# A change to a kernel

A Trainium2 kernel in Tile. Each change is traced through the code before it is run; then its result is given, and at the end why.

## The inputs

From the reference program:

~~~python
D_MODEL = 2048
BATCH = 1
SEQ = 256
DEPTH = 1
DEC_BATCH = 1
DEC_SEQ = 32
PAST_LEN = 256
CHUNK = 64
Q_BLOCK = 128
HEAD_DIM = 128
SELF_WIDTH = 1536
DIFF_HEADS = SELF_WIDTH // (2 * HEAD_DIM)
DIFF_VDIM = 2 * HEAD_DIM
SB_HEADS = SELF_WIDTH // HEAD_DIM
MEM_HEADS = 4
MEM_WIDTH = MEM_HEADS * HEAD_DIM
MIX_WIDTH = SELF_WIDTH + MEM_WIDTH
N_MEM = 256
IN_WIDTH = 3 * SELF_WIDTH + MEM_WIDTH
N_BUCKETS = 32
MAX_DISTANCE = 128
PEER_HEADS = 8
PEER_QDIM = 256
N_KEYS = 128
N_EXPERTS = N_KEYS * N_KEYS
PEER_TOPK = 16
PEER_BLOCK = 256
N_MIXERS = 2
N_DIFF = (DEPTH + 1) // 2
ALPHA = (2 * DEPTH) ** 0.25
BETA = (8 * DEPTH) ** -0.25
LN_EPS = 1e-5
kernel_name = "hybrid_diffattn_stickbreak_peer_stream_step"
_drawn_inputs = setup_inputs
def setup_inputs(seed: int = 0) -> dict:
    key = jax.random.key(seed)
    ks = jax.random.split(key, 20)
    def nrm(k, shape, scale):
        return jax.random.normal(k, shape, jnp.float32) * scale
    return {
        "x_prompt": nrm(ks[0], (BATCH, SEQ, D_MODEL), 1.0),
        "x_sample": nrm(ks[1], (DEC_BATCH, DEC_SEQ, D_MODEL), 1.0),
        "cache_self_k": nrm(ks[2], (DEPTH, DEC_BATCH, PAST_LEN, SELF_WIDTH), 1.0),
        "cache_self_v": nrm(ks[3], (DEPTH, DEC_BATCH, PAST_LEN, SELF_WIDTH), 1.0),
        "cache_mem_k": nrm(ks[4], (DEPTH, DEC_BATCH, N_MEM, MEM_HEADS, HEAD_DIM), 1.0),
        "cache_mem_v": nrm(ks[5], (DEPTH, DEC_BATCH, N_MEM, MEM_HEADS, HEAD_DIM), 1.0),
        "mem_prompt": nrm(ks[6], (BATCH, N_MEM, D_MODEL), 1.0),
        "w_in": nrm(ks[7], (DEPTH, D_MODEL, IN_WIDTH), D_MODEL ** -0.5),
        "w_o": nrm(ks[8], (DEPTH, MIX_WIDTH, D_MODEL), BETA * MIX_WIDTH ** -0.5),
        "w_mem_k": nrm(ks[9], (DEPTH, D_MODEL, MEM_WIDTH), D_MODEL ** -0.5),
        "w_mem_v": nrm(ks[10], (DEPTH, D_MODEL, MEM_WIDTH), D_MODEL ** -0.5),
        "rel_bias_table": nrm(ks[11], (N_BUCKETS, DIFF_HEADS), 0.5),
        "diff_lambda": nrm(ks[12], (N_DIFF, 4, HEAD_DIM), 0.1),
        "diff_subln_g": 1.0 + nrm(ks[13], (N_DIFF, DIFF_VDIM), 0.02),
        "ln_g": 1.0 + nrm(ks[14], (DEPTH, 2, D_MODEL), 0.02),
        "ln_b": nrm(ks[15], (DEPTH, 2, D_MODEL), 0.02),
        "peer_w_q": nrm(ks[16], (DEPTH, D_MODEL, PEER_HEADS * PEER_QDIM), D_MODEL ** -0.5),
        "peer_sub_keys": nrm(ks[17], (DEPTH, PEER_HEADS, 2, N_KEYS, PEER_QDIM // 2), (PEER_QDIM // 2) ** -0.5),
        "peer_u": nrm(ks[18], (DEPTH, N_EXPERTS, D_MODEL), D_MODEL ** -0.5),
        "peer_v": nrm(ks[19], (DEPTH, N_EXPERTS, D_MODEL), BETA * PEER_HEADS ** -0.5),
    }
def setup_inputs(seed=0):
    import zlib
    import numpy as np
    out = dict(_drawn_inputs(seed))
    spreads = {}
    factors = {'diff_subln_g': 5.358, 'cache_mem_k': 4.225, 'cache_mem_v': 3.358}
    for name, (base, spread) in spreads.items():
        noise = np.random.default_rng([zlib.crc32(name.encode()), seed]).standard_normal(out[name].shape)
        drawn = base * np.exp(spread * noise) if base else spread * noise
        out[name] = __import__('jax').numpy.asarray(drawn.astype(out[name].dtype))
    for name, factor in factors.items():
        out[name] = (out[name] * factor).astype(out[name].dtype)
    return out
~~~

## The kernel

This version passes the check below. Parts that the changes do not touch are left out, as marked.

~~~python
from collections import deque
from contextlib import ExitStack
import concourse.bass as bass
import concourse.tile as tile
from concourse import mybir
from concourse._compat import with_exitstack
from concourse.masks import make_identity
F32 = mybir.dt.float32
F32R = mybir.dt.float32r
I32 = mybir.dt.int32
U32 = mybir.dt.uint32
AF = mybir.ActivationFunctionType
OP = mybir.AluOpType
AX = mybir.AxisListType
P = 128
D = 2048
DT = 16
NTOK = 288
ND = 224
NPROMPT = 256
NNEW = 32
SW = 1536
HEADS = 6
MEMH = 4
ALPHA = 2.0 ** 0.25
EPS = 1e-5
SCALE = 128.0 ** -0.5
LAM_INIT = 0.8 - 0.6
NEG = -1.0e30
NREL = 416
K = 16
NKEY = 128
SPLIT = 96
AHEAD = 2
RAW = 4
G0 = 64
GFIRST = 40
VEND = 226
URATE = 0.38
@with_exitstack
def tile_stream_step(ctx: ExitStack, tc, xT_d, xn_d, memT_d, ckT_d, cv_d, cmkT_d, cmv_d,
                     win_d, wo_d, wmk_d, wmv_d, rel_d, hot_d, lam_d, sub_d, lncol_d, lnrow_d,
                     wq_d, keys_d, ut_d, u_d, v_d,
                     y_o, kT_o, v_o, mkT_o, mv_o, dbg=None, stop=None):
    nc = tc.nc
    dbg = dbg or {}
    def dump(name, src):
        if name in dbg:
            nc.gpsimd.dma_start(dbg[name], src)
    const = ctx.enter_context(tc.tile_pool(name="const", bufs=1))
    strm = ctx.enter_context(tc.tile_pool(name="strm", bufs=3))
    psA = ctx.enter_context(tc.tile_pool(name="psA", bufs=4, space=bass.MemoryType.PSUM))
    psB = ctx.enter_context(tc.tile_pool(name="psB", bufs=4, space=bass.MemoryType.PSUM))
    dram = ctx.enter_context(tc.tile_pool(name="dram", bufs=1, space=bass.MemoryType.DRAM))
    ctx.enter_context(tc.manual_schedule())
    bank = [0]
    def num():
        bank[0] += 1
        return bank[0]
    def pa():
        return psA.tile([P, 512], F32, tag="a", name=f"pa{num()}")
    def pb():
        return psB.tile([P, 512], F32, tag="b", name=f"pb{num()}")
    def split_to(hi, lo, raw):
        nc.scalar.copy(hi, raw)
        nc.vector.tensor_sub(lo, raw, hi.bitcast(F32))
    keep = ctx.enter_context(tc.tile_pool(name="keep", bufs=1))
    x1g = keep.tile([P, D], F32, tag="x1g", name="x1g")
    e1T = keep.tile([P, ND], F32, tag="e1T", name="e1T")
    e2T = keep.tile([P, ND], F32, tag="e2T", name="e2T")
    gT = keep.tile([P, ND], F32, tag="gT", name="gT")
    ne1T = keep.tile([P, ND], F32, tag="ne1T", name="ne1T")
    ngT = keep.tile([P, ND], F32, tag="ngT", name="ngT")
    gidx = keep.tile([P, 2, 64], I32, tag="gidx", name="gidx")
    ggate = keep.tile([P, 64], F32, tag="ggate", name="ggate")
    gact = keep.tile([P, 2, 64], F32, tag="gact", name="gact")
    x1T_s = dram.tile([DT, P, ND], F32, tag="x1Ts", name="x1Ts")
    oTs = ExitStack()
    oTp = oTs.enter_context(tc.tile_pool(name="oTp", bufs=1, side="right"))
    oTh = oTp.tile([P, DT, NTOK], F32R, tag="oTh", name="oTh")
    oTl = oTp.tile([P, DT, NTOK], F32R, tag="oTl", name="oTl")
    xs = ExitStack()
    xp = xs.enter_context(tc.tile_pool(name="xp", bufs=1))
    xh = xp.tile([P, DT, NTOK], F32R, tag="xh", name="xh")
    xl = xp.tile([P, DT, NTOK], F32R, tag="xl", name="xl")
    mkT = xp.tile([P, MEMH, NPROMPT], F32, tag="mkT", name="mkT")
    mv = xp.tile([P, 2, 512], F32, tag="mv", name="mv")
    ms = ExitStack()
    memp = ms.enter_context(tc.tile_pool(name="memp", bufs=1, side="right"))
    memh = memp.tile([P, DT, NPROMPT], F32R, tag="memh", name="memh")
    meml = memp.tile([P, DT, NPROMPT], F32R, tag="meml", name="meml")
    def flat(t, a, b):
        return t[:, a:b].rearrange("p a b -> p (a b)")
    def mem_chunk(c):
        a, b = 4 * c, 4 * c + 4
        return flat(memT_d, a, b), 1024, flat(memh, a, b), flat(meml, a, b)
    def x_chunk(c):
        a, b = 3 * c, min(3 * c + 3, DT)
        return flat(xT_d, a, b), (b - a) * NTOK, flat(xh, a, b), flat(xl, a, b)
    def weight(src):
        return src, 1024, None, None
    M = [mem_chunk(c) for c in range(4)]
    X = [x_chunk(c) for c in range(6)]
    MK = [weight(wmk_d[h, half]) for h in range(MEMH) for half in range(2)]
    MV = [weight(wmv_d[u]) for u in range(8)]
    plan = [M[0], MK[0], M[1], M[2], MK[1], M[3], MK[2], MK[3], X[0], MK[4], MK[5], X[1], MK[6], X[2], MK[7], X[3],
            MV[0], X[4], MV[1], X[5]] + MV[2:]
    A1_TILES = []
    for h in range(HEADS):
        A1_TILES += [("v", h, c, 24 + 2 * h + c) for c in range(2)]
        A1_TILES += [("q", h, c, 2 * h + c) for c in range(2)]
        A1_TILES += [("k", h, c, 12 + 2 * h + c) for c in range(2)]
        if 1 <= h <= MEMH:
            A1_TILES.append(("m", h - 1, 0, 35 + h))
    plan += [weight(win_d[t, half]) for *_, t in A1_TILES for half in range(2)]
    plan += [weight(wo_d[c, half]) for half in range(2) for c in range(4)]
    plan += [weight(wo_d[c, half]) for c in range(4, DT) for half in range(2)]
    Q_TILES = [2 * (pr + 4 * r) + c for pr in range(4) for r in range(2) for c in range(2)]
    plan += [weight(wq_d[t, half]) for half in range(2) for t in Q_TILES[:2]]
    plan += [weight(wq_d[t, half]) for t in Q_TILES[2:] for half in range(2)]
    plan += [weight(ut_d[i, half]) for i in range(NKEY) for half in range(2)]
    plan += [weight(v_d[i * P:(i + 1) * P, half * 1024:(half + 1) * 1024]) for half in range(2) for i in range(NKEY)]
    loaded, parts = {}, {}
    at = {"load": 0, "split": 0, "take": 0}
    def stream(n, ahead=AHEAD):
        while at["split"] <= min(n + ahead, len(plan) - 1):
            k = at["split"]
            while at["load"] <= min(k, len(plan) - 1):
                load_next()
            src, cols, hi, lo = plan[k]
            if hi is None:
                hi = strm.tile([P, 1024], F32R, tag="hi", name=f"hi{k}")
                lo = strm.tile([P, 1024], F32R, tag="lo", name=f"lo{k}")
                parts[k] = (hi, lo)
            split_to(hi, lo, loaded.pop(k)[:, :cols])
            at["split"] += 1
        while at["load"] <= min(n + RAW, len(plan) - 1):
            load_next()
    def load_next():
        k = at["load"]
        src, cols, _, _ = plan[k]
        raw = strm.tile([P, 1024], F32, tag="raw", name=f"raw{k}", bufs=RAW)
        nc.sync.dma_start(raw[:, :cols], src)
        loaded[k] = raw
        at["load"] += 1
    def take(ahead=AHEAD):
        while plan[at["take"]][2] is not None:
            at["take"] += 1
        n = at["take"]
        at["take"] += 1
        stream(n, ahead)
        return parts.pop(n)
    stages = []
    slow = deque()
    pace = {"rate": 0.0, "left": 0.0}
    def tick():
        for g in list(stages):
            try:
                next(g)
            except StopIteration:
                stages.remove(g)
        pace["left"] = min(pace["left"] + pace["rate"], 2.0 * pace["rate"])
        while pace["left"] > 0 and slow:
            try:
                pace["left"] -= next(slow[0])
            except StopIteration:
                slow.popleft()
    def drain(gen):
        for _ in gen:
            pass
    def mm_unit(ps, half, mh, ml, n, ticks=(3, 7)):
        hi, lo = take()
        for k in range(8):
            d = half * 8 + k
            wh, wl = hi[:, k * P:(k + 1) * P], lo[:, k * P:(k + 1) * P]
            nc.tensor.matmul(ps[:, :n], wh, mh[:, d, :n], start=(d == 0), stop=False)
            nc.tensor.matmul(ps[:, :n], wh, ml[:, d, :n], start=False, stop=False)
            nc.tensor.matmul(ps[:, :n], wl, mh[:, d, :n], start=False, stop=(d == DT - 1))
            if k in ticks:
                tick()
    def proj(mh, ml, n):
        ps = pa()
        for half in range(2):
            mm_unit(ps, half, mh, ml, n)
        return ps
    def rsqrt(pool, out, v, n, rows=P):
        t = pool.tile([P, 3, n], F32, tag=f"rs{n}", name=f"rs{num()}")[:rows]
        nc.scalar.activation(t[:, 1], v, AF.Sqrt, bias=eps[:rows])
        nc.vector.tensor_scalar(t[:, 0], v, EPS, None, op0=OP.add)
        nc.vector.reciprocal(t[:, 1], t[:, 1])
        nc.vector.tensor_mul(t[:, 2], t[:, 1], t[:, 1])
        nc.vector.tensor_mul(t[:, 2], t[:, 2], t[:, 0])
        nc.vector.tensor_scalar(t[:, 2], t[:, 2], -0.5, 1.5, op0=OP.mult, op1=OP.add)
        nc.vector.tensor_mul(out, t[:, 1], t[:, 2])
    stream(-1)
    eps = const.tile([P, 1], F32, tag="eps", name="eps")
    nc.vector.memset(eps, EPS)
    ident = const.tile([P, P], F32, tag="ident", name="ident")
    make_identity(nc, ident)
    identr = const.tile([P, P], F32R, tag="identr", name="identr")
    nc.vector.tensor_copy(identr, ident)
    iota = const.tile([P, NKEY], F32, tag="iota", name="iota")
    nc.gpsimd.iota(iota, pattern=[[1, NKEY]], base=0, channel_multiplier=0,
                   allow_small_or_imprecise_dtypes=True)
    lncol = const.tile([P, 2, DT], F32, tag="lncol", name="lncol")
    nc.gpsimd.dma_start(lncol, lncol_d)
    hot = memp.tile([32, NREL], F32, tag="hot", name="hot")
    nc.gpsimd.dma_start(hot, hot_d)
    rel = memp.tile([32, HEADS], F32, tag="rel", name="rel")
    nc.gpsimd.dma_start(rel, rel_d)
    relb = memp.tile([32, HEADS, P], F32, tag="relb", name="relb")
    bvec = memp.tile([P, HEADS, NREL], F32, tag="bvec", name="bvec")
    W = HEADS * NREL
    bias_s = dram.tile([P, W], F32, tag="bias", name="bias_s")
    def bias_job():
        nc.vector.tensor_copy(relb, rel.unsqueeze(2).to_broadcast([32, HEADS, P]))
        yield
        for h in range(HEADS):
            ps = pb()
            nc.tensor.matmul(ps[:, :NREL], relb[:, h], hot, start=True, stop=True)
            yield
            nc.scalar.copy(bvec[:, h], ps[:, :NREL])
        nc.gpsimd.dma_start(bias_s, bvec.rearrange("p a b -> p (a b)"))
    for h in range(MEMH):
        ps = proj(memh, meml, NPROMPT)
        nc.scalar.copy(mkT[:, h], ps[:, :NPROMPT])
        if h == 0:
            stages.append(bias_job())
    nc.gpsimd.dma_start(mkT_o.rearrange("(h p) t -> p h t", p=P), mkT)
    pv = [pa(), pa()]
    for u in range(8):
        hi, lo = take()
        for kk in range(2):
            d = 2 * u + kk
            wh, wl = hi[:, kk * 512:(kk + 1) * 512], lo[:, kk * 512:(kk + 1) * 512]
            for t in range(2):
                mh, ml = memh[:, d, t * P:(t + 1) * P], meml[:, d, t * P:(t + 1) * P]
                nc.tensor.matmul(pv[t], mh, wh, start=(d == 0), stop=False)
                nc.tensor.matmul(pv[t], mh, wl, start=False, stop=False)
                nc.tensor.matmul(pv[t], ml, wh, start=False, stop=(d == DT - 1))
        tick()
    for t in range(2):
        nc.scalar.copy(mv[:, t], pv[t])
    nc.gpsimd.dma_start(mv_o.rearrange("(t p) c -> p t c", p=P), mv)
    while stages:
        tick()
    ms.close()
    ats = ExitStack()
    att = ats.enter_context(tc.tile_pool(name="att", bufs=1, side="right"))
    wk = ats.enter_context(tc.tile_pool(name="wk", bufs=2, side="right"))
    b0 = att.tile([P, HEADS, P], F32, tag="b0", name="b0")
    b1 = att.tile([P, HEADS, 2 * P], F32, tag="b1", name="b1")
    bS = att.tile([NNEW, HEADS, NTOK], F32, tag="bS", name="bS")
    bs = bias_s[:]
    def diag(off, rows, n):
        return bass.AP(tensor=bs.tensor, offset=bs.offset + off, ap=[[W - 1, rows], [NREL, HEADS], [1, n]])
    nc.gpsimd.dma_start(b0, diag(288, P, P))
    nc.gpsimd.dma_start(b1, diag(160, P, 2 * P))
    nc.gpsimd.dma_start(bS, diag(32, NNEW, NTOK))
    lamv = att.tile([P, 4, P], F32, tag="lamv", name="lamv")
    nc.gpsimd.dma_start(lamv, lam_d.unsqueeze(0).to_broadcast([P, 4, P]))
    subg = att.tile([P, 2 * P], F32, tag="subg", name="subg")
    nc.gpsimd.dma_start(subg, sub_d.to_broadcast([P, 2 * P]))
    cmk = att.tile([P, MEMH, 256], F32, tag="cmk", name="cmk")
    nc.gpsimd.dma_start(cmk, cmkT_d)
    cmv = att.tile([P, 2, 512], F32, tag="cmv", name="cmv")
    nc.gpsimd.dma_start(cmv, cmv_d)
    lams = att.tile([P, 4], F32, tag="lams", name="lams")
    lamt = att.tile([P, P], F32, tag="lamt", name="lamt")
    neglam = lams[:, 3:4]
    def setup_job():
        for _ in range(14):
            yield
        nc.vector.memset(b0[0:64, :, 64:128], NEG)
        nc.vector.memset(b1[0:64, :, 192:256], NEG)
        yield
        for j in range(2):
            nc.vector.scalar_tensor_tensor(lamt, lamv[:, 2 * j], 1.0, lamv[:, 2 * j + 1], op0=OP.mult, op1=OP.mult,
                                           accum_out=lams[:, j:j + 1])
        yield
        nc.scalar.activation(lams[:, 0:2], lams[:, 0:2], AF.Exp)
        yield
        nc.vector.tensor_sub(lams[:, 2:3], lams[:, 1:2], lams[:, 0:1])
        nc.vector.tensor_scalar(neglam, lams[:, 2:3], -LAM_INIT, None, op0=OP.add)
    def out_T(ps, kt):
        split_to(oTh[:, kt], oTl[:, kt], ps[:, :NTOK])
    def diff_attend(h, qT, kT, vT, ck, cv):
        vn = wk.tile([P, 2, 256], F32, tag="vn", name=f"vn{h}", bufs=1)
        vs = wk.tile([NNEW, 256], F32, tag="vs", name=f"vs{h}", bufs=1)
        tv, ts = pb(), pb()
        for t in range(2):
            for c in range(2):
                nc.tensor.transpose(tv[:, (2 * t + c) * P:(2 * t + c + 1) * P], vT[:, c, t * P:(t + 1) * P], ident)
        for c in range(2):
            nc.tensor.transpose(ts[:NNEW, c * P:(c + 1) * P], vT[:, c, NPROMPT:NTOK], ident)
        yield
        nc.scalar.copy(vn.rearrange("p a b -> p (a b)"), tv)
        nc.scalar.copy(vs, ts[:NNEW, :256])
        nc.gpsimd.dma_start(v_o[0:NPROMPT, h * 256:(h + 1) * 256].rearrange("(t p) c -> p t c", p=P), vn)
        nc.gpsimd.dma_start(v_o[NPROMPT:NTOK, h * 256:(h + 1) * 256], vs)
        TT = ((0, P, P, b0), (P, P, 2 * P, b1), (NPROMPT, NNEW, NTOK, bS))
        L = [wk.tile([P, 2, nk], F32, tag=f"L{t}", name=f"L{h}_{t}", bufs=1)[:rows]
             for t, (_, rows, nk, _) in enumerate(TT)]
        st = [wk.tile([P, 12], F32, tag=f"st{t}", name=f"st{h}_{t}")[:rows] for t, (_, rows, _, _) in enumerate(TT)]
        pl = [pb(), pb()]
        for t in range(2):
            q0, rows, nk, _ = TT[t]
            for c in range(2):
                nc.tensor.matmul(pl[t][:, c * nk:(c + 1) * nk], qT[:, c, q0:q0 + rows], kT[:, c, 0:nk],
                                 start=True, stop=True)
        yield
        for t in range(2):
            nk, bt = TT[t][2:]
            nc.vector.scalar_tensor_tensor(L[t], pl[t][:, :2 * nk].rearrange("p (c k) -> p c k", c=2), SCALE,
                                           bt[:, h].unsqueeze(1).to_broadcast([P, 2, nk]), op0=OP.mult, op1=OP.add)
        ps = [pb(), pb()]
        for c in range(2):
            nc.tensor.matmul(ps[c][:NNEW, :256], qT[:, c, NPROMPT:NTOK], ck[:, c], start=True, stop=True)
            nc.tensor.matmul(ps[c][:NNEW, 256:NTOK], qT[:, c, NPROMPT:NTOK], kT[:, c, NPROMPT:NTOK],
                             start=True, stop=True)
        yield
        for c in range(2):
            nc.vector.scalar_tensor_tensor(L[2][:, c], ps[c][:NNEW, :NTOK], SCALE, bS[:, h], op0=OP.mult, op1=OP.add)
        for t in range(2):
            nc.vector.tensor_reduce(out=st[t][:, 0:2], in_=L[t], op=OP.max, axis=AX.X)
            nc.vector.tensor_scalar(st[t][:, 2:4], st[t][:, 0:2], -1.0, None, op0=OP.mult)
        yield
        nc.vector.tensor_reduce(out=st[2][:, 0:2], in_=L[2], op=OP.max, axis=AX.X)
        nc.vector.tensor_scalar(st[2][:, 2:4], st[2][:, 0:2], -1.0, None, op0=OP.mult)
        def expo(t):
            for c in range(2):
                nc.scalar.activation(L[t][:, c], L[t][:, c], AF.Exp, bias=st[t][:, 2 + c:3 + c],
                                     accum_out=st[t][:, 4 + c:5 + c])
        w = [wk.tile([P, nk], F32, tag=f"w{t}", name=f"w{h}_{t}", bufs=1)[:rows]
             for t, (_, rows, nk, _) in enumerate(TT)]
        def weights(t):
            rows = TT[t][1]
            nc.vector.reciprocal(st[t][:, 6:8], st[t][:, 4:6])
            nc.vector.scalar_tensor_tensor(st[t][:, 8:9], st[t][:, 7:8], neglam[:rows], st[t][:, 4:5],
                                           op0=OP.mult, op1=OP.mult)
            nc.vector.scalar_tensor_tensor(w[t], L[t][:, 1], st[t][:, 8:9], L[t][:, 0], op0=OP.mult, op1=OP.add)
        expo(0)
        expo(1)
        yield
        expo(2)
        weights(0)
        weights(1)
        yield
        weights(2)
        wT = [wk.tile([P, nb, rows], F32, tag=f"wT{t}", name=f"wT{h}_{t}", bufs=1)
              for t, (nb, rows) in enumerate(((1, P), (2, P), (3, NNEW)))]
        tp = [pb(), pb()]
        nc.tensor.transpose(tp[0][:, 0:P], w[0], ident)
        for b in range(2):
            nc.tensor.transpose(tp[0][:, (b + 1) * P:(b + 2) * P], w[1][:, b * P:(b + 1) * P], ident)
        yield
        nc.scalar.copy(wT[0][:, 0], tp[0][:, 0:P])
        nc.scalar.copy(wT[1].rearrange("p b q -> p (b q)"), tp[0][:, P:3 * P])
        for b in range(3):
            n = P if b < 2 else NNEW
            nc.tensor.transpose(tp[1][:n, b * NNEW:(b + 1) * NNEW], w[2][:, b * P:b * P + n], ident[:NNEW, :NNEW])
        yield
        nc.scalar.copy(wT[2][:, 0:2], tp[1][:, :2 * NNEW].rearrange("p (b q) -> p b q", b=2))
        nc.scalar.copy(wT[2][:NNEW, 2], tp[1][:NNEW, 2 * NNEW:3 * NNEW])
        po = [pb(), pb(), pb()]
        nc.tensor.matmul(po[0][:, :256], wT[0][:, 0], vn[:, 0], start=True, stop=True)
        for b in range(2):
            nc.tensor.matmul(po[1][:, :256], wT[1][:, b], vn[:, b], start=(b == 0), stop=(b == 1))
# ... lines 369 to 372 left out
        o = [wk.tile([P, 256], F32, tag=f"o{t}", name=f"o{h}_{t}", bufs=1)[:rows] for t, (_, rows, _, _) in enumerate(TT)]
        sq = wk.tile([P, 256], F32, tag="sq", name=f"sq{h}", bufs=1)
        ss = wk.tile([P, 2, 3], F32, tag="ss", name=f"ss{h}")
# ... lines 376 to 402 left out
    def mem_attend(h, mq):
        TT = ((0, P, mkT[:, h]), (P, P, mkT[:, h]), (NPROMPT, NNEW, cmk[:, h]))
# ... lines 405 to 408 left out
        st = [wk.tile([P, 4], F32, tag=f"ms{t}", name=f"ms{h}_{t}")[:rows] for t, (_, rows, _) in enumerate(TT)]
        p = [wk.tile([P, 256], F32, tag=f"o{t}", name=f"mp{h}_{t}", bufs=1)[:rows] for t, (_, rows, _) in enumerate(TT)]
# ... lines 411 to 429 left out
        pT = wk.tile([P, 2, NTOK], F32, tag="pT", name=f"pT{h}", bufs=1)
        nc.scalar.copy(pT[:, :, :NPROMPT], tp[0].rearrange("p (b q) -> p b q", b=2))
        nc.scalar.copy(pT[:, :, NPROMPT:], tp[1][:, :2 * NNEW].rearrange("p (b q) -> p b q", b=2))
        yield
        po = pb()
# ... lines 435 to 444 left out
    def attend_chain():
        while True:
            while attends:
                busy.append(1)
                yield from attends.popleft()
                busy.pop()
                yield
            yield
    chain = attend_chain()
    stages.append(chain)
    T = {}
    for nm, h, c, _ in A1_TILES:
        if nm == "v" and c == 0:
            T = {}
            ck = wk.tile([P, 2, 256], F32, tag="ck", name=f"ck{h}")
            nc.gpsimd.dma_start(ck, ckT_d[:, h])
            cv = wk.tile([P, 2, 256], F32, tag="cv", name=f"cv{h}")
            nc.gpsimd.dma_start(cv, cv_d[:, :, h * 256:(h + 1) * 256])
        ps = proj(xh, xl, NTOK)
        if nm == "m":
            mq = wk.tile([P, NTOK], F32, tag="mq", name=f"mq{h}")
            nc.scalar.copy(mq, ps[:, :NTOK])
            attends.append(mem_attend(h, mq))
            continue
        if c == 0:
            T[nm] = wk.tile([P, 2, NTOK], F32, tag=nm + "T", name=f"{nm}T{h}")
        nc.scalar.copy(T[nm][:, c], ps[:, :NTOK])
        if nm == "k" and c == 1:
            nc.gpsimd.dma_start(kT_o[h * 256:(h + 1) * 256].rearrange("(c p) t -> p c t", p=P), T[nm])
            attends.append(diff_attend(h, T["q"], T["k"], T["v"], ck, cv))
    pw = [pa() for _ in range(4)]
    for c in range(4):
        mm_unit(pw[c], 0, oTh, oTl, NTOK, ticks=(1, 3, 5, 7))
    while attends or busy:
        tick()
    stages.remove(chain)
# ... lines 481 to 487 left out
    x1p = x1s.enter_context(tc.tile_pool(name="x1p", bufs=1))
    x1h = x1p.tile([P, DT, NTOK], F32R, tag="x1h", name="x1h")
    x1l = x1p.tile([P, DT, NTOK], F32R, tag="x1l", name="x1l")
    qp = x1s.enter_context(tc.tile_pool(name="qp", bufs=2))
    keys = qp.tile([P, 16, NKEY], F32, tag="keys", name="keys", bufs=1)
    ns = ExitStack()
    nat = ns.enter_context(tc.tile_pool(name="nat", bufs=1))
    nwk = ns.enter_context(tc.tile_pool(name="nwk", bufs=3))
    xn = nat.tile([P, 3, D], F32, tag="xn", name="xn")
    grow = nat.tile([P, 2, D], F32, tag="grow", name="grow")
    def load_rows(c):
        cs = slice(c * 256, (c + 1) * 256)
        nc.gpsimd.dma_start(xn[:, :, cs], xn_d[:, :, cs])
    def load_norm(c):
        cs = slice(c * 512, (c + 1) * 512)
        nc.gpsimd.dma_start(grow[:, :, cs], lnrow_d[:, 0, cs].unsqueeze(0).to_broadcast([P, 2, 512]))
        nc.gpsimd.dma_start(keys[:, 4 * c:4 * c + 4], keys_d[:, 4 * c:4 * c + 4])
    for c in range(2):
        load_rows(c)
    stat = nat.tile([P, 3, DT, 6], F32, tag="stat", name="stat")
    mvr = nat.tile([P, 3, 4], F32, tag="mvr", name="mvr")
    def residual(c, ps):
        ot = nwk.tile([P, 3, P], F32, tag="ot", name=f"ot{c}", bufs=5)
        nc.scalar.copy(ot[:, 0:2].rearrange("p a b -> p (a b)"), ps[:, 0:256])
        nc.scalar.copy(ot[:, 2].rearrange("p (a b) -> p a b", a=2),
                       ps[:, ND:NTOK].unsqueeze(1).to_broadcast([P, 2, 64]))
        for _ in range(max(1, 8 - c)):
# ... lines 515 to 524 left out
    def start_residual(c, ps):
        g = residual(c, ps)
        next(g)
        stages.append(g)
    for c in range(4):
        mm_unit(pw[c], 1, oTh, oTl, NTOK)
# ... lines 531 to 533 left out
    for c in range(4, DT):
# ... lines 535 to 537 left out
        elif c < 12:
            load_norm(c - 8)
    while stages:
        tick()
    for t in range(3):
# ... lines 543 to 548 left out
    xcp = xcs.enter_context(tc.tile_pool(name="xcp", bufs=1, side="right"))
    ux = xcp.tile([P, DT, 2, ND], F32R, tag="ux", name="ux")
    tks = ExitStack()
    tk = tks.enter_context(tc.tile_pool(name="tk", bufs=1, side="right"))
    tw = tks.enter_context(tc.tile_pool(name="tw", bufs=1, side="right"))
    s_all = tk.tile([P, 20, 2, NKEY], F32, tag="sall", name="s_all")
    best = tk.tile([P, 3, 8, K], F32, tag="best", name="best")
    e1n = tk.tile([P, 3, 8, K], F32, tag="e1n", name="e1n")
    e2n = tk.tile([P, 3, 8, K], F32, tag="e2n", name="e2n")
    gn = best
    ROWS = (P, 96, P)
    def topk(units):
        V = nc.vector
        st = []
        for q, (t, h, u) in enumerate(units):
            R = ROWS[t]
            def new(tag, shape, dt=F32, share=None, q=q, R=R, t=t, h=h):
                return tw.tile([P] + shape, dt, tag=f"{share or tag}{q}", name=f"{tag}{t}_{h}")[:R]
            st.append(dict(R=R, s=s_all[:R, u], sv=new("sv", [2, K]), si=new("si", [2, K], U32), sf=new("sf", [2, K]),
                           s2=new("s2", [2, NKEY]), ca=new("ca", [K, K]), new=new, pos=new("pos", [K], U32),
                           ab=new("ab", [2, K], U32), abf=new("abf", [2, K]), bv=best[:R, t, h],
# ... lines 570 to 574 left out
        for x, c in both:
            V.max_index(out=x["si"][:, c, 0:8], in_max=x["sv"][:, c, 0:8], in_values=x["s"][:, c])
            if c == 0 and x is st[-1]:
                yield 0.64 * n
        yield 0.22 * n
# ... lines 580 to 588 left out
        for x in st:
            R = x["R"]
# ... lines 591 to 617 left out
        for c, key in ((0, "ca"), (1, "cb")):
            for x in st:
                R = x["R"]
# ... lines 621 to 632 left out
    def gates(t, nh):
        R = ROWS[t]
        g = gn[:R, t, :nh]
        bt = best[:R, t, :nh]
        sm = tw.tile([P, 2, 8], F32, tag="gsm", name=f"gsm{t}")[:R, :, :nh]
# ... lines 638 to 646 left out
    def dense_choice(t):
        yield from gates(t, 8)
        R = ROWS[t]
        for src, dst in ((e1n, e1T), (e2n, e2T), (gn, gT)):
            tp = pb()
            nc.tensor.transpose(tp[:, :R], src[:R, t].rearrange("p h k -> p (h k)"), ident[:R, :R])
            yield 0.8
            nc.scalar.copy(dst[:, t * P:t * P + R], tp[:, :R])
            yield 0.8
        ts = slice(t * P, t * P + R)
# ... lines 657 to 660 left out
    def gathered_choice():
        yield from gates(2, 4)
        nc.vector.tensor_copy(ggate, gn[:, 2, 0:4].rearrange("p h k -> p (h k)"))
        ef = tw.tile([P, 2, 64], F32, tag="ca0", name="ef")
# ... lines 665 to 673 left out
    def rows_job():
        for a in range(2):
            cs = slice(a * 1024, (a + 1) * 1024)
            nc.vector.tensor_mul(x1g[:, cs], xn[:, 2, cs], grow[:, 0, cs])
            yield 1.15
            nc.vector.tensor_add(x1g[:, cs], x1g[:, cs], grow[:, 1, cs])
            yield 1.15
        ns.close()
        dump("x1g", x1g)
    def copy_job():
        for d4 in range(4):
            ds = slice(4 * d4, 4 * d4 + 4)
            nc.scalar.copy(ux[:, ds, 0], x1h[:, ds, :ND].bitcast(F32))
            yield
            nc.scalar.copy(ux[:, ds, 1], x1l[:, ds, :ND].bitcast(F32))
            yield
    def normed_rows(c2):
        cw = slice(c2 * 256, (c2 + 1) * 256)
        for t in range(2):
            nc.scalar.activation(xn[:, t, cw], xn[:, t, cw], AF.Identity, bias=mvr[:, t, 3:4], scale=mvr[:, t, 2:3])
        nc.vector.tensor_scalar(xn[:, 2, cw], xn[:, 2, cw], mvr[:, 2, 2:3], mvr[:, 2, 3:4], op0=OP.mult, op1=OP.add)
    def normed_turn(c):
        tp = pb()
        cs = slice(c * P, (c + 1) * P)
        nc.tensor.transpose(tp[:, 0:P], xn[:, 0, cs], ident)
        nc.tensor.transpose(tp[:, P:2 * P], xn[:, 1, cs], ident)
        nc.tensor.transpose(tp[:, 2 * P:NTOK], xn[32:64, 2, cs], ident[32:64, 32:64])
        return tp
    def normed_hi(c, tp):
        xr = nwk.tile([P, NTOK], F32, tag="xr", name=f"xr{c}", bufs=6)
        nc.vector.tensor_scalar(xr, tp[:, :NTOK], lncol[:, 0, c:c + 1], lncol[:, 1, c:c + 1], op0=OP.mult, op1=OP.add)
        nc.scalar.copy(x1h[:, c], xr)
        nc.gpsimd.dma_start(x1T_s[c], xr[:, :ND])
        return xr
    def normed_lo(c, xr):
        nc.vector.tensor_sub(x1l[:, c], xr, x1h[:, c].bitcast(F32))
    def scores(qT, h, r, c, sp, s2):
# ... lines 711 to 716 left out
        if c == 1:
            nc.scalar.copy(s_all[:, h].rearrange("p a b -> p (a b)"), sp[:, :256])
            nc.scalar.copy(s_all[:96, 8 + h].rearrange("p a b -> p (a b)"), sp[:96, 256:])
            if r == 1:
                pr = h - 4
                nc.scalar.copy(s_all[:, 16 + pr].rearrange("p a b -> p (a b)"), s2[:, :256])
                if pr % 2:
                    at1 = min(1, len(slow))
                    slow.insert(at1, topk([(2, pr - 1, 15 + pr), (2, pr, 16 + pr)]))
                    if pr == 3:
                        slow.insert(at1 + 1, gathered_choice())
                slow.append(topk([(0, pr, pr), (0, h, h)]))
    tiles = [(pr, r, c) for pr in range(4) for r in range(2) for c in range(2)]
    banks = {}
    def done(q, ps):
        pr, r, c = tiles[q]
        h = pr + 4 * r
        if r == 0 and c == 0:
            banks["s2"] = pb()
        if c == 0:
            banks["sp"] = pb()
        qT = qp.tile([P, NTOK], F32, tag="qT", name=f"qT{q}")
        nc.scalar.copy(qT, ps[:, :NTOK])
        stages.append(scores(qT, h, r, c, banks["sp"], banks["s2"]))
    pq = [pa(), pa()]
    normed_rows(0)
    normed_rows(1)
    turned = {c: normed_turn(c) for c in range(3)}
    raws = {c: normed_hi(c, turned.pop(c)) for c in range(2)}
    normed_lo(0, raws.pop(0))
    for half in range(2):
        units = [take(AHEAD - q) for q in range(2)] if half == 0 else [take(0)]
        if half == 0:
            turns = [(k, q) for k in range(8) for q in range(2)]
        else:
            turns = [(0, 0), (1, 0), (0, 1), (1, 1)] + [(k, q) for k in range(2, 8) for q in range(2)]
        seen = set()
        for k, q in turns:
            d = half * 8 + k
            if k not in seen:
                seen.add(k)
                if d % 2 == 0 and d // 2 + 2 < 8:
                    normed_rows(d // 2 + 2)
                if d + 3 < DT:
                    turned[d + 3] = normed_turn(d + 3)
                if d + 2 < DT:
                    raws[d + 2] = normed_hi(d + 2, turned.pop(d + 2))
                if d + 1 < DT:
                    normed_lo(d + 1, raws.pop(d + 1))
            if q == len(units):
                units.append(take(0))
            if half == 1 and k == 4 and q == 0:
                stream(at["take"] - 1, 1)
            hi, lo = units[q]
            wh, wl = hi[:, k * P:(k + 1) * P], lo[:, k * P:(k + 1) * P]
            nc.tensor.matmul(pq[q][:, :NTOK], wh, x1h[:, d], start=(d == 0), stop=False)
            nc.tensor.matmul(pq[q][:, :NTOK], wh, x1l[:, d], start=False, stop=False)
            nc.tensor.matmul(pq[q][:, :NTOK], wl, x1h[:, d], start=False, stop=(d == DT - 1))
    dump("x1h", x1h.bitcast(F32))
    slow.append(rows_job())
    stages.append(copy_job())
    pace["rate"] = 0.85
    for q in range(2):
        done(q, pq[q])
    for q in range(2, 16):
        done(q, proj(x1h, x1l, NTOK))
    while stages:
        tick()
    if "s_all" in dbg:
# ... lines 786 to 788 left out
    x1s.close()
    slow.append(dense_choice(0))
    for h in range(0, 8, 2):
        slow.append(topk([(1, h, 8 + h), (1, h + 1, 9 + h)]))
    slow.append(dense_choice(1))
    gat = ctx.enter_context(tc.tile_pool(name="gat", bufs=3))
    tmpp = ctx.enter_context(tc.tile_pool(name="tmpp", bufs=2))
    bigs = ExitStack()
    bigA = bigs.enter_context(tc.tile_pool(name="bigA", bufs=1)).tile([P, SPLIT, ND], F32, tag="bigA", name="bigA")
    big = [(0, SPLIT, bigA)]
    def hrow(i):
        return bigA[:, i] if i < SPLIT else big[1][2][:, i - SPLIT]
    u_rows = u_d.rearrange("e (a d) -> (e a) d", a=2)
    v_rows = v_d.rearrange("e (a d) -> (e a) d", a=2)
    class Rows:
        def __init__(self, table, name, use):
            self.table, self.name, self.use = table, name, use
            self.tiles, self.used = {}, 0
        def fetch(self, g):
            s, a = divmod(g, 2)
            if g < 128:
                t = gat.tile([P, 1024], F32, tag="rows", name=f"{self.name}{s}_{a}")
                nc.gpsimd.indirect_dma_start(out=t, out_offset=None, in_=self.table,
                                             in_offset=bass.IndirectOffsetOnAxis(ap=gidx[:, a, s:s + 1], axis=0))
                self.tiles[g] = t
        def upto(self, n):
            while self.used < min(n, 128):
                g = self.used
                if g == 0:
                    for k in range(3):
                        self.fetch(k)
                self.use(*divmod(g, 2), self.tiles.pop(g))
                self.fetch(g + 3)
                self.used += 1
    def use_u(s, a, rows):
        nc.vector.scalar_tensor_tensor(rows, rows, 1.0, x1g[:, a * 1024:(a + 1) * 1024], op0=OP.mult, op1=OP.mult,
                                       accum_out=gact[:, a, s:s + 1])
    def one_hots(t0):
        Bt = big[2].tile([P, 2, NKEY], F32, tag="ohB", name=f"ohB{t0}")
        At = big[2].tile([P, 2, NKEY], F32, tag="ohA", name=f"ohA{t0}")
        nc.vector.tensor_tensor(out=Bt, in0=iota.unsqueeze(1).to_broadcast([P, 2, NKEY]),
                                in1=e2T[:, t0:t0 + 2].unsqueeze(2).to_broadcast([P, 2, NKEY]), op=OP.is_equal)
        for j in range(2):
            t = t0 + j
            nc.scalar.activation(At[:, j], iota, AF.Abs, bias=ne1T[:, t:t + 1])
            nc.scalar.activation(At[:, j], At[:, j], AF.Relu, bias=gT[:, t:t + 1], scale=ngT[:, t:t + 1])
        return Bt, At
    def gate_in(t0, ps, done):
        pg = ps.rearrange("p (t i) -> p i t", t=4)
        for i0, n, bt in big[:2]:
            a = min(max(done - i0, 0), n)
            if a > 0:
                sl = bt[:, 0:a, t0:t0 + 4]
                nc.vector.tensor_tensor(out=sl, in0=sl, in1=pg[:, i0:i0 + a], op=OP.mult)
            if a < n:
                nc.vector.tensor_copy(bt[:, a:n, t0:t0 + 4], pg[:, i0 + a:i0 + n])
    def finish_act(i, ps, gated):
        small = tmpp.tile([P, ND], F32R, tag="small", name=f"small{i}")
        nc.scalar.copy(small, ps[:, ND:2 * ND])
        yield
        nc.tensor.matmul(ps[:, :ND], identr, small, start=False, stop=True, skip_group_check=True)
# ... lines 850 to 852 left out
        else:
            tmp = tmpp.tile([P, ND], F32, tag="tmp", name=f"tmp{i}")
# ... lines 855 to 859 left out
    def gate_jobs():
        hots, banks = {}, {}
        n2 = ND // 2
        for j in range(n2 + 4):
# ... lines 864 to 866 left out
            if 0 <= m < n2:
                if m % 2 == 0:
                    banks[m // 2] = pb()
                Bt, At = hots.pop(m)
                for k in range(2):
                    c = (2 * (m % 2) + k) * P
                    nc.tensor.matmul(banks[m // 2][:, c:c + P], Bt[:, k], At[:, k], start=True, stop=True)
            g = j - 3
            if g >= 0 and g % 2 == 0 and g // 2 in banks:
                yield g // 2, banks.pop(g // 2)
            else:
                yield None
    gates_it = None
# ... lines 880 to 883 left out
    for i in range(NKEY):
        ps = pa()
        for half in range(2):
            n = 2 * i + half
            hi, lo = take()
            for k in range(8):
                d = half * 8 + k
                wh, wl = hi[:, k * P:(k + 1) * P], lo[:, k * P:(k + 1) * P]
                nc.tensor.matmul(ps[:, :2 * ND], wh, ux[:, d].rearrange("p a t -> p (a t)"), start=(d == 0), stop=False,
                                 skip_group_check=True)
# ... lines 894 to 896 left out
            if i == G0 - 1 and half == 0:
                if dbg is not None and "trace" in dbg:
                    print("left", len(slow), "from", g_from)
                while slow:
                    drain(slow.popleft())
                tks.close()
                bigB = bigs.enter_context(tc.tile_pool(name="bigB", bufs=1)).tile([P, NKEY - SPLIT, ND], F32, tag="bigB",
                                                                                 name="bigB")
                big.append((SPLIT, NKEY - SPLIT, bigB))
                ohs = ExitStack()
                big.append(ohs.enter_context(tc.tile_pool(name="ohp", bufs=2, side="right")))
# ... lines 908 to 914 left out
            if "gathered" in flags:
# ... lines 916 to 918 left out
                if i < G0:
                    ug.upto(GFIRST * (n + 1 - g_from) // (2 * G0 - g_from))
                else:
                    ug.upto(GFIRST + (128 - GFIRST) * (n + 1 - 2 * G0) // (2 * (NKEY - G0) - 4))
        g = finish_act(i, ps, gated)
        next(g)
        stages.append(g)
    assert ug.used == 128 and gated == ND
    while stages:
        tick()
    ohs.close()
    xcs.close()
    dump("big", bigA)
    vw = ctx.enter_context(tc.tile_pool(name="vw", bufs=2, side="right"))
    yT = ctx.enter_context(tc.tile_pool(name="yp", bufs=1, side="right")).tile([P, DT, ND], F32, tag="yT", name="yT")
    batches = {}
    def batch(b, pieces=1):
        if b < 64:
            i = 4 * (b % 32)
            bt, o = (bigA, i) if i < SPLIT else (bigB, i - SPLIT)
            hs = vw.tile([P, 4, 2, ND], F32R, tag="hs", name=f"hs{b}")
            w = 4 // pieces
            for q in range(pieces):
                split_to(hs[:, q * w:(q + 1) * w, 0], hs[:, q * w:(q + 1) * w, 1], bt[:, o + q * w:o + (q + 1) * w])
            batches[b] = hs
    batch(0, 4)
    vacc = x1g
    def gathered_h():
# ... lines 947 to 958 left out
        yield 0.1
    slow.append(gathered_h())
    for d4 in range(4):
        nc.gpsimd.dma_start(yT[:, 4 * d4:4 * d4 + 4], x1T_s[4 * d4:4 * d4 + 4].rearrange("a p b -> p a b"))
    def use_v(s, a, rows):
        va = vacc[:, a * 1024:(a + 1) * 1024]
        nc.vector.scalar_tensor_tensor(va, rows, ggate[:, s:s + 1], va, op0=OP.mult, op1=OP.add)
    def evac(half, dt, acc):
        d = half * 8 + dt
        small = tmpp.tile([P, ND], F32R, tag="small", name=f"vsm{d}")
        nc.scalar.copy(small, acc[:, ND:2 * ND])
        yield
        nc.tensor.matmul(acc[:, :ND], identr, small, start=False, stop=True, skip_group_check=True)
        nc.vector.scalar_tensor_tensor(yT[:, d], yT[:, d], ALPHA, acc[:, :ND], op0=OP.mult, op1=OP.add)
    def stats(pool, rows, n):
        st = pool.tile([P, n, 6], F32, tag="nst", name=f"nst{num()}", bufs=2)[:rows]
        mr = pool.tile([P, 4], F32, tag="nmr", name=f"nmr{num()}", bufs=2)[:rows]
        return st, mr
    def scale_shift(pool, st, mr, rows):
        nc.vector.bn_aggr(mr[:, 0:2], st.rearrange("p a b -> p (a b)"))
        rsqrt(pool, mr[:, 2:3], mr[:, 1:2], 1, rows)
        nc.vector.scalar_tensor_tensor(mr[:, 3:4], mr[:, 0:1], -1.0, mr[:, 2:3], op0=OP.mult, op1=OP.mult)
    def ln_row(t, which, rows, c):
        nc.gpsimd.dma_start(t, lnrow_d[which:which + 1, 1, c * 1024:(c + 1) * 1024].to_broadcast([rows, 1024]))
    last = {}
    def finish_gathered():
        up = [gat.tile([P, 1024], F32, tag="rows", name=f"up{c}") for c in range(2)]
# ... lines 986 to 993 left out
        gb = [gat.tile([P, 1024], F32, tag="rows", name=f"gb{j}") for j in range(2)]
# ... lines 995 to 1002 left out
        for c in range(2):
# ... lines 1004 to 1011 left out
            if c == 0:
                gb = [gat.tile([P, 1024], F32, tag="rows", name=f"gb{2 + j}") for j in range(2)]
# ... lines 1014 to 1016 left out
        for c in range(2):
            ln_row(vacc[:, c * 1024:(c + 1) * 1024], 0, P, c)
            t = gat.tile([P, 1024], F32, tag="rows", name=f"bb{c}")
# ... lines 1020 to 1027 left out
    def turn(g, t):
        R = rows2[t]
        nat2[g, t] = tp = pa() if t == 0 else pb()
        for m in range(4):
            nc.tensor.transpose(tp[:R, m * P:(m + 1) * P], yT[:, 4 * g + m, t * P:t * P + R], ident)
    def quarter_stats(g, t):
        nc.vector.bn_stats(vs[t][0][:, g], nat2[g, t][:rows2[t]])
    for half in range(2):
        tail = 2 + half
        groups = [[i] for i in range(NKEY - tail)] + [list(range(NKEY - tail, NKEY))]
        for group in groups:
            last_group = len(group) > 1
            units = []
            for q, i in enumerate(group):
                units.append(take(AHEAD - q))
                if i % 4 == 1:
                    batch((half * NKEY + i) // 4 + 1)
            if last_group and half == 1:
                while slow:
                    drain(slow.popleft())
            if group[0] == 0:
                accs = [None] * 8
            for dt in range(8):
                if group[0] == 0:
                    if half and dt == 2:
                        drain(evs)
                    accs[dt] = pa() if dt < 4 else pb()
                for (hi, lo), i in zip(units, group):
                    hs = batches[(half * NKEY + i) // 4]
                    wh, wl = hi[:, dt * P:(dt + 1) * P], lo[:, dt * P:(dt + 1) * P]
                    nc.tensor.matmul(accs[dt][:, :2 * ND], wh, hs[:, i % 4].rearrange("p a t -> p (a t)"),
                                     start=(i == 0), stop=False, skip_group_check=True)
                    nc.tensor.matmul(accs[dt][:, :ND], wl, hs[:, i % 4, 0], start=False, stop=False,
                                     skip_group_check=True)
                if last_group:
# ... lines 1063 to 1066 left out
                    evs = g
                    if half == 1 and dt in (5, 6):
                        turn(dt - 5, 0)
                        quarter_stats(dt - 5, 0)
            if last_group and half == 1:
                drain(evs)
            n = half * NKEY + group[-1]
            if n % 4 == 3:
                del batches[n // 4]
            tick()
            if "vacc" in flags and vg.used < 128:
                if v_from is None:
                    v_from = n
                vg.upto(128 * (n + 1 - v_from) // (VEND - v_from))
                if vg.used == 128:
                    slow.append(finish_gathered())
    bigs.close()
    fin = ctx.enter_context(tc.tile_pool(name="fin", bufs=1))
# ... lines 1085 to 1089 left out
    def shifted(t):
        for g in range(4):
            outs[t, g] = fin.tile([P, 512], F32, tag=f"o{t}_{g}", name=f"fo{t}_{g}")[:rows2[t]]
            nc.scalar.activation(outs[t, g], nat2[g, t][:rows2[t]], AF.Identity, bias=vs[t][1][:, 3:4],
                                 scale=vs[t][1][:, 2:3])
    def finished(t):
        R = rows2[t]
        for g in range(4):
            cs = slice(g * 512, (g + 1) * 512)
            o = outs[t, g]
            nc.vector.tensor_mul(o, o, vacc[:R, cs])
            b = last[g // 2][:R, (g % 2) * 512:(g % 2 + 1) * 512]
            (nc.vector if g % 2 else nc.gpsimd).tensor_tensor(out=o, in0=o, in1=b, op=OP.add)
            nc.sync.dma_start(y_o[t * P:t * P + R, cs], o)
    scale_shift(fin, vs[0][0], vs[0][1], rows2[0])
# ... lines 1105 to 1111 left out
def _bucket_hot():
    import numpy as np
    rel = np.arange(NREL) - 288
    n = np.abs(rel)
    big = 8 + sum((n >= t).astype(np.int64) for t in (12, 16, 23, 32, 46, 64, 91))
    b = np.where(rel > 0, 16, 0) + np.where(n < 8, n, big)
    return (np.arange(32)[:, None] == b[None, :]).astype(np.float32)
def _layout(i):
    import numpy as np
    def c(a):
        return np.ascontiguousarray(a)
    def wtile(w):
        return c(w.reshape(2, 8, P, w.shape[1] // P, P).transpose(3, 0, 2, 1, 4).reshape(-1, 2, P, 1024))
# ... lines 1125 to 1151 left out
_OUTS = [("y", (NTOK, D)), ("kT", (SW, NTOK)), ("vn", (NTOK, SW)), ("mkT", (512, 256)), ("mvn", (256, 512))]
def kernel(**inputs):
# ... lines 1154 to 1158 left out
    args = [nc.dram_tensor("in_" + n, a.shape, mybir.dt.from_np(a.dtype), kind="ExternalInput").ap()
            for n, a in arrays.items()]
    args += [nc.dram_tensor("out_" + n, s, F32, kind="ExternalOutput").ap() for n, s in _OUTS]
# ... lines 1162 to 1170 left out
~~~

## The check

Each version is built for the chip and then run in the instruction-level simulator with its race detector on. The run must end, and the outputs must be finite and agree with the reference within bounds. A version can fail by a data race, a semaphore race, a deadlock, NaN or inf, wrong values, a read of memory that it has not written, or a refusal by the build. The simulator fills memory that was never written with NaN and refuses most reads of bytes that still belong to an earlier tile. Tile gives a tile its slot at its first write; tiles of one tag take their slots in the order in which the code first writes them, while other ready work may be reordered; a deadlock over slots is found when the kernel is built.

## Change 1, to the kernel above

~~~diff
--- before.py
+++ after.py
@@ -120,7 +120,7 @@
     plan += [weight(wq_d[t, half]) for t in Q_TILES[2:] for half in range(2)]
     plan += [weight(ut_d[i, half]) for i in range(NKEY) for half in range(2)]
     plan += [weight(v_d[i * P:(i + 1) * P, half * 1024:(half + 1) * 1024]) for half in range(2) for i in range(NKEY)]
-    loaded, parts = {}, {}
+    loaded, parts, pending = {}, {}, []
     at = {"load": 0, "split": 0, "take": 0}
     def stream(n, ahead=AHEAD):
         while at["split"] <= min(n + ahead, len(plan) - 1):
@@ -132,10 +132,18 @@
                 hi = strm.tile([P, 1024], F32R, tag="hi", name=f"hi{k}")
                 lo = strm.tile([P, 1024], F32R, tag="lo", name=f"lo{k}")
                 parts[k] = (hi, lo)
-            split_to(hi, lo, loaded.pop(k)[:, :cols])
+                raw = loaded.pop(k)
+                nc.scalar.copy(hi, raw)
+                pending.append((hi, lo, raw))
+            else:
+                split_to(hi, lo, loaded.pop(k)[:, :cols])
             at["split"] += 1
         while at["load"] <= min(n + RAW, len(plan) - 1):
             load_next()
+    def settle():
+        while pending:
+            hi, lo, raw = pending.pop(0)
+            nc.vector.tensor_sub(lo, raw, hi.bitcast(F32))
     def load_next():
         k = at["load"]
         src, cols, _, _ = plan[k]
@@ -148,6 +156,7 @@
             at["take"] += 1
         n = at["take"]
         at["take"] += 1
+        settle()
         stream(n, ahead)
         return parts.pop(n)
     stages = []
@@ -165,6 +174,7 @@
                 pace["left"] -= next(slow[0])
             except StopIteration:
                 slow.popleft()
+        settle()
     def drain(gen):
         for _ in gen:
             pass
~~~

### Trace

1. The diff, hunk by hunk.
   - Hunk 1 adds a Python list `pending` beside `loaded` and `parts`.
   - Hunk 2, in `stream`: a weight unit (`hi is None`) now issues only `nc.scalar.copy(hi, raw)` and appends `(hi, lo, raw)` to `pending`. An activation chunk still goes through `split_to`. A new `settle()` issues `nc.vector.tensor_sub(lo, raw, hi.bitcast(F32))` for each pending entry. Tags touched: `hi` and `lo` (3 slots each), `raw` (4 slots).
   - Hunk 3, in `take`: `settle()` runs before `stream(n, ahead)`.
   - Hunk 4, in `tick`: `settle()` runs at the end.

2. Operands of the moved subtraction. `tensor_sub` takes SBUF float32 `raw`, `hi.bitcast(F32)` and float32r `lo`, each [128, 1024], as `split_to` did. The old call sliced `[:, :cols]`, and `weight` returns 1024 columns, so the whole tile is the same region. Both inputs start at partition 0, so the Trainium skill's rule about two SBUF inputs in different quadrants is not touched. The names `hi`, `lo` and `raw` come from the tuple, so no stale closure is involved. Legal.

3. The start. `stream(-1)` has a limit of -1 + 2 = 1. Index 0 is `M[0]`, split at once into `memh`/`meml`. Index 1 is `MK[0]`: hi1 is written, lo1 is left pending. Loads run to index 3, filling the four `raw` slots with raw0 to raw3. Then `proj(memh, meml, NPROMPT)` calls `mm_unit` with half 0, which calls `take()`. Index 0 has a non-None hi and is skipped, so n = 1. `settle()` issues lo1 = raw1 - hi1, and `stream(1, 2)` follows. lo1 is written before any matmul reads it, so this trip is sound.

4. Does the settle in `take` always cover the unit that `take` returns? It does only if unit n was split in an earlier call. In a run of consecutive weight units taken with the default depth, take n-1 splits through n+1, so unit n is already pending or settled when take n begins. But `take` skips the activation chunks, so n can jump by more than one. The beginning of the plan mixes them:
   - index 0 `M[0]`, 1 `MK[0]`, 2 `M[1]`, 3 `M[2]`, 4 `MK[1]`, 5 `M[3]`, 6 `MK[2]`, 7 `MK[3]`.

5. The second take. During take n = 1, `stream(1, 2)` splits indices 2 and 3 (limit 3), both chunks through `split_to`; at["split"] becomes 4 and loads run to 5. `pending` is empty after lo1. In the first half-unit the ticks at k = 3 and k = 7 settle nothing, since `pending` is empty. Then half 1 calls `take()`: at["take"] is 2, `M[1]` and `M[2]` are skipped, and n = 4. `settle()` finds an empty list. `stream(4, 2)` now splits 4, 5 and 6: hi4 copied and (hi4, lo4, raw4) appended; chunk 5 split at once; hi6 copied and its tuple appended. `return parts.pop(n)` hands hi4 and lo4 to `mm_unit` with lo4 unwritten.

6. Is there any settle before the first read of lo4? `mm_unit` runs, for k = 0, the third matmul
   `nc.tensor.matmul(ps[:, :n], wl, mh[:, d, :n], start=False, ...)`
   with `wl = lo[:, 0:128]`. Its first `tick()` comes after k = 3, as `ticks=(3, 7)`. So four matmuls, at d = 8, 9, 10 and 11, read columns 0 to 511 of lo4 before `settle()` inside `tick` issues the subtraction. Nothing else writes lo4. The following subtraction is ordered after those reads, if at all, as a write after a read; no dependency can make the matmul wait for a write that the code places later. In the old code `split_to` wrote lo4 inside `stream`, before the return. This suspicion goes through to a failure.

7. What do those bytes hold? Tag `lo` has 3 slots. Only lo1 has been first written, so lo4 has no slot and no data at the matmul. Whatever space the operand resolves to, this tile has never been written there. That is a read of unwritten memory. Any NaN would be the consequence in PSUM.

8. Does the same occur later? In the query phase, let n0 be the first `wq_d` unit, with takes of default depth before it. `take(2)` at n0 splits through n0+2, and `take(1)` at n0+1 adds nothing. In half 1, `take(0)` at n0+2 adds nothing, then `units.append(take(0))` at n0+3 splits n0+3 inside the call itself. The matmuls at (0, 1) and (1, 1) read that lo, and no tick appears in the loop. A second instance, with not even a settle at k = 3. The last V group takes with depths 2, 1 and 0 (and one further at -1 for tail 3's `AHEAD - q` only if q reaches 3; tail 3 stops at q = 2), so its limit stays at the group's last unit, split by the first take and settled by the second.

9. Raw slots. At take n = 4 loads run to 8, and raw8 needs a `raw` slot while the last reader of raw4, the subtraction, comes later in the code. Could that stall for ever? The load sits on the sync queue, while the subtraction is on Vector and needs raw4 and hi4, both already produced, not raw8. It does not close a cycle on its own. In the steady state raw n+4 follows the settle of n, so the matter vanishes there.

10. Steady state of the U stream: take n settles unit n+1 or finds it done, splits n+2, and the subtraction of n+2 is issued at the next tick or take. lo n+2 reuses the slot of lo n-1, whose matmuls are already issued. Sound.

11. Weighing. The first fault met is in the very first projection, second half: lo4 read with no preceding write, on every schedule, because the program order itself puts the read first. The repeat in the query phase is later. A build that cannot place a tile read before its first write might stop on slots instead, which leaves some weight for a deadlock or a refusal, and NaN is the downstream effect. The forecast is a read of unwritten memory.

Verdict before the run: it reads memory that it has not written, or goes out of bounds (chance of passing: 3 in 100).

### Result

The version read memory that it had not written, or went out of bounds.

~~~text
RuntimeError: Attempt to read data for sbuf tensor lo4_169 (id: 41) accessed memory that's uninitialized
~~~

## Trying a fix

Steps 5 and 6 found it: `lo4` in the message is unit 4, split inside its own `take`, after that call's `settle()`. Step 8's `take(0)` has the same slip. The repair subtracts at once for `k <= n` inside `stream`, before later loads reuse the `raw` slot.

~~~diff
--- before.py
+++ after.py
@@ -136,4 +136,6 @@
                 nc.scalar.copy(hi, raw)
                 pending.append((hi, lo, raw))
+                if k <= n:
+                    settle()
             else:
                 split_to(hi, lo, loaded.pop(k)[:, :cols])
~~~

A unit split in its own `take` now gets `lo` before it is returned, in both places; units ahead stay deferred and are settled by the next `tick` or `take`. At unit 4, `raw4` is read before `raw8` is loaded. No tile is added, so space totals stay. The remaining risk is a second fault hidden so far, in left-out lines or slot order, but the printed takes all hold, so a pass is likely. Chance of passing: 93 in 100.

The patched version passed the check.

The run confirms that the early read at unit 4 is gone and that no second fault shows in the simulator; the patched version was not run on a chip. The patch cures the fault. It gives up the deferral for the two units split inside their own `take`, so their copy and subtraction are again issued together. A settle in `take` between `stream(n, ahead)` and the return (not run) would also remove the early read, but it would settle the units ahead as well and so take back nearly all of the deferral. Both instances share one line, and no run tested the query-phase one alone.

## Why change 1 failed

The deciding rule is the check's: a version can fail by a read of memory that it has not written, and no dependency orders a read after a write that the code places later. Before the change, `split_to` wrote both parts inside `stream`, before `take` returned them. A chip would be harmed too (not run): by the code's order those matmuls would multiply whatever bytes lay there.

The trace in hindsight. The forecast was right. Steps 4 to 6 decided it, and they hold: the skip from n = 1 to n = 4 outruns the two-unit lookahead.

Step 8 names the first two turns of its second instance. As it says, that loop has no tick, so the third matmul of the q = 1 turn for each of the eight k in half 1 reads the lo of unit n0+3 unwritten. In the patched version that unit is settled inside its own call.

Step 9's answer to its slot doubt held: the failing version was built and reached the simulator with raw8 loaded ahead of raw4's subtraction in the code. The patched version puts that subtraction first. Step 10 rests partly on left-out lines of the U loop.

To carry over. When a write is deferred to a later flush, check every call that can produce and return the same item, especially where the index skips entries or the lookahead is reduced to 0: the flush must come, in the code's order, before the first read of the item. Where nothing flushes between the return and that read, it must come before the return.
